# A change to a kernel

A Trainium2 kernel in raw Bass. Each change is traced through the code before it is run; then its result is given, and at the end why.

## The inputs

From the reference program:

~~~python
D_MODEL = 1024
BATCH = 1
SEQ = 512
DEPTH = 2
DEC_BATCH = 8
DEC_SEQ = 4
PAST_LEN = 2048
PAGE_SIZE = 128
N_MIXERS = 2
N_ATTN_LAYERS = (DEPTH + 1) // 2
N_CONV_LAYERS = DEPTH // 2
HEAD_DIM = 64
N_HEADS = D_MODEL // HEAD_DIM
N_KV_HEADS = 4
GQA_GROUP = N_HEADS // N_KV_HEADS
WINDOW = 128
BLOCK = WINDOW
WIN_BUF = min(WINDOW, PAST_LEN)
CONV_WIDTH = 31
D_CONV = D_MODEL
N_GROUPS = 4
EXPERTS_PER_GROUP = 8
N_EXPERTS = N_GROUPS * EXPERTS_PER_GROUP
TOP_K_IN_GROUP = 2
D_EXPERT = D_MODEL // 4
EPS = 1e-6
NEG_INF = -1e30
kernel_name = 'hybrid_swa_sink_conformer_hmoe_step'
_drawn_inputs = setup_inputs
def setup_inputs(seed: int = 0) -> dict:
    key = jax.random.key(seed)
    ks = jax.random.split(key, 32)
    f32 = jnp.float32
    def nrm(k, shape, scale):
        return jax.random.normal(k, shape, f32) * scale
    qkv_out = (N_HEADS + 2 * N_KV_HEADS) * HEAD_DIM
    return {
        'x_prompt': nrm(ks[0], (BATCH, SEQ, D_MODEL), 1.0),
        'x_sample': nrm(ks[1], (DEC_BATCH, DEC_SEQ, D_MODEL), 1.0),
        'cache_k': nrm(ks[2], (N_ATTN_LAYERS, DEC_BATCH, WIN_BUF, N_KV_HEADS, HEAD_DIM), 1.0),
        'cache_v': nrm(ks[3], (N_ATTN_LAYERS, DEC_BATCH, WIN_BUF, N_KV_HEADS, HEAD_DIM), 1.0),
        'state_conv': nrm(ks[4], (N_CONV_LAYERS, DEC_BATCH, CONV_WIDTH - 1, D_CONV), 1.0),
        'w_qkv': nrm(ks[5], (N_ATTN_LAYERS, D_MODEL, qkv_out), D_MODEL ** -0.5),
        'w_o': nrm(ks[6], (N_ATTN_LAYERS, N_HEADS * HEAD_DIM, D_MODEL), (N_HEADS * HEAD_DIM) ** -0.5),
        'attn_sinks': nrm(ks[7], (N_ATTN_LAYERS, N_HEADS), 0.5),
        'w_pw1': nrm(ks[8], (N_CONV_LAYERS, D_MODEL, 2 * D_CONV), D_MODEL ** -0.5),
        'b_pw1': nrm(ks[9], (N_CONV_LAYERS, 2 * D_CONV), 0.02),
        'w_dw': nrm(ks[10], (N_CONV_LAYERS, CONV_WIDTH, D_CONV), CONV_WIDTH ** -0.5),
        'b_dw': nrm(ks[11], (N_CONV_LAYERS, D_CONV), 0.02),
        'conv_ln_g': 1.0 + nrm(ks[12], (N_CONV_LAYERS, D_CONV), 0.02),
        'conv_ln_b': nrm(ks[13], (N_CONV_LAYERS, D_CONV), 0.02),
        'w_pw2': nrm(ks[14], (N_CONV_LAYERS, D_CONV, D_MODEL), D_CONV ** -0.5),
        'b_pw2': nrm(ks[15], (N_CONV_LAYERS, D_MODEL), 0.02),
        'norm_mix_g': 1.0 + nrm(ks[16], (DEPTH, D_MODEL), 0.02),
        'norm_ffn_g': 1.0 + nrm(ks[17], (DEPTH, D_MODEL), 0.02),
        'w_group_router': nrm(ks[18], (DEPTH, D_MODEL, N_GROUPS), D_MODEL ** -0.5),
        'b_group_router': nrm(ks[19], (DEPTH, N_GROUPS), 0.01),
        'w_expert_router': nrm(ks[20], (DEPTH, D_MODEL, N_EXPERTS), D_MODEL ** -0.5),
        'b_expert_router': nrm(ks[21], (DEPTH, N_EXPERTS), 0.01),
        'w_gate': nrm(ks[22], (DEPTH, N_EXPERTS, D_MODEL, D_EXPERT), D_MODEL ** -0.5),
        'w_up': nrm(ks[23], (DEPTH, N_EXPERTS, D_MODEL, D_EXPERT), D_MODEL ** -0.5),
        'w_down': nrm(ks[24], (DEPTH, N_EXPERTS, D_EXPERT, D_MODEL), D_EXPERT ** -0.5),
        'final_norm_g': 1.0 + nrm(ks[25], (D_MODEL,), 0.02),
    }
def setup_inputs(seed=0):
    import zlib
    import numpy as np
    out = dict(_drawn_inputs(seed))
    spreads = {}
    factors = {}
    for name, (base, spread) in spreads.items():
        noise = np.random.default_rng([zlib.crc32(name.encode()), seed]).standard_normal(out[name].shape)
        drawn = base * np.exp(spread * noise) if base else spread * noise
        out[name] = jnp.asarray(drawn.astype(out[name].dtype))
    for name, factor in factors.items():
        out[name] = (out[name] * factor).astype(out[name].dtype)
    return out
~~~

## The kernel

This version passes the check below. Parts that the changes do not touch are left out, as marked.

~~~python
from contextlib import ExitStack
import numpy as np
import concourse.bass as bass
from concourse import mybir
from concourse.alu_op_type import AluOpType as ALU
F32 = mybir.dt.float32
F32R = mybir.dt.float32r
I32 = mybir.dt.int32
U32 = mybir.dt.uint32
ACT = mybir.ActivationFunctionType
AX_X = mybir.AxisListType.X
ds = bass.ds
P = 128
D = 1024
KT = D // P
NP, NB, NQ = 512, 8, 4
NS = NB * NQ
T = NP + NS
TH = T // 2
NT = 5
H, HKV, DH = 16, 4, 64
G4 = H // HKV
WIN = 128
CW = 31
HIST = CW - 1
SEG = HIST + NQ
UW = HIST + NP + NB * SEG
NG, EG, NE = 4, 8, 32
NR = NG + NE
F = 256
CAP = 80
CHUNKS = -(-T // CAP)
PAIRS = 2 * T
FAR = 1.0e6
LOW = -3.0e38
HIDE = 1.0e31
EPS = 1e-6
RING = 3
V_MIX, V_FFN, V_BA, V_BG, V_BDW, V_LNG, V_LNB, V_BPW2, V_DW = 0, 2, 4, 5, 6, 7, 8, 9, 10
NV = V_DW + CW
PE_TAPS = 3
ACT_TAPS = 8
END_TAPS = 10
def rows_of(t):
    return P if t < 4 else NS
class Steps:
    def __init__(self, eng, sem, start=0):
        self.eng, self.sem, self.start, self.n = eng, sem, start, 0
    def wait_before_last(self):
        self.eng.wait_ge(self.sem, self.start + self.n - 1)
    def done(self, ins):
        ins.then_inc(self.sem, 1)
        self.n += 1
    def wait(self):
        self.eng.wait_ge(self.sem, self.start + self.n)
    def link(self, ins):
        self.done(ins)
        self.wait()
def after(eng, sem, n):
    if not (isinstance(n, int) and n <= 0):
        eng.wait_ge(sem, n)
def settle(eng, sem):
    eng.sem_inc(sem, 1)
def hybrid_step(nc, x_prompt, x_sample, cache_k, cache_v, state_conv, w_qkv, w_o, attn_sinks,
                w_pw1, b_pw1, w_dw, b_dw, conv_ln_g, conv_ln_b, w_pw2, b_pw2, norm_mix_g, norm_ffn_g,
                w_group_router, b_group_router, w_expert_router, b_expert_router,
                w_gate, w_up, w_down, final_norm_g,
                y_prompt, y_sample, k_prompt, v_prompt, conv_prompt, k_sample, v_sample, conv_sample):
    ctx = ExitStack()
    def sb(name, shape, dt=F32):
        return ctx.enter_context(nc.sbuf_tensor(name, shape, dt))
    in_use = []
    def sem(name):
        in_use.append(nc.alloc_semaphore(name))
        return in_use[-1]
    def semaphores_back():
        nc.clear_and_free_semaphores(in_use)
        in_use.clear()
        nc.all_engine_barrier()
    with ctx:
        ps = ctx.enter_context(nc.psum_tensor("ps", [P, 8, 512], F32))
        x_T = sb("x_T", [P, KT, T])
        at = {}
        at["h_T"] = nc.sbuf_base
        h_T = sb("h_T", [P, KT, T])
        at["ring"] = nc.sbuf_base
        ring = sb("ring", [P, RING, 6144])
        wring = sb("wring", [P, 2, KT, P])
        at["A"] = nc.sbuf_base
        areaA = sb("areaA", [P, KT * T])
        at["B"] = nc.sbuf_base
        areaB = sb("areaB", [P, KT * UW])
        at["C"] = nc.sbuf_base
        areaC = sb("areaC", [P, KT * T])
        areaS = sb("areaS", [P, 5120])
        ident = sb("ident", [P, P])
        ones = sb("ones", [P, P])
        before = sb("before", [P, P])
        slot_no = sb("slot_no", [P, P])
        chan = sb("chan", [P, KT, NV])
        w_route = sb("w_route", [P, KT, NG + NE])
        small = sb("small", [P, 160])
        idx = sb("idx", [P, 12], U32)
        h_rows = nc.dram_tensor("h_rows", [T, D], F32, kind="Internal").ap()
        pair_rows = nc.dram_tensor("pair_rows", [PAIRS, D], F32, kind="Internal").ap()
        def halves(name, shape, area, first=0):
            return nc.alloc_sbuf_tensor_at(name, shape, F32R, offset=at[area] + 4 * first)
        w_halves_C = halves("w_halves_C", [P, 2, 2, KT, P], "C")
        w_halves_A = halves("w_halves_A", [P, 2, 2, KT, P], "A")
        x_halves = halves("x_halves", [P, 2, KT, T], "ring", 9728)
        down_halves = halves("down_halves", [P, 2, 2, D], "h_T")
        hid_halves = halves("hid_T_halves", [P, 2, 2, CAP], "A", 4032)
        qkv_operand = (x_halves[:, 0], x_halves[:, 1])
        back_operand = (halves("x_high", [P, KT, T], "h_T")[:, :, :], halves("x_low", [P, KT, T], "B", 2048)[:, :, :])
        h_flat = h_T[:, :, :].rearrange("p k t -> p (k t)")
        q_T = areaA[:, :].rearrange("p (k t) -> p k t", t=T)
        c_T = q_T
        o_T = areaC[:, :].rearrange("p (k t) -> p k t", t=T)
        v_rows = areaS[:, 2752:2752 + NT * 256].rearrange("p (t n) -> p t n", t=NT)
        k_T = areaS[:, 4032:4032 + 2 * T].rearrange("p (m t) -> p m t", m=2)
        state_rows = areaA[0:4 * HIST, 0:2048].rearrange("p (i n) -> p i n", i=2)
        eps_col = small[:, 0:1]
        alibi = areaB[:, 0:H * 256].rearrange("p (h s) -> p h s", h=H)
        sink8, sink_row = areaB[:, 4096:4112], small[0:1, 16:32]
        scratch = ring[:, :, :].rearrange("p s n -> p (s n)")
        s_key_rows = scratch[:, 0:2048].rearrange("p (b n) -> p b n", b=NB)
        s_val_rows = scratch[:, 2048:4096].rearrange("p (b n) -> p b n", b=NB)
        s_keys_T = scratch[:, 4096:6144].rearrange("p (b m s) -> p b m s", b=NB, m=2)
        NK = WIN + NS
        s_bias = scratch[:, 6144:6144 + NB * NK].rearrange("p (b s) -> p b s", b=NB)
        s_q_new = scratch[:, 7424:7424 + KT * NS].rearrange("p (b k t) -> p b k t", b=NB, k=KT)
        s_pick, s_sink_col, s_row = scratch[0:H, 7680:7808], small[0:H, 32:33], small[:, 34:36]
        s_sink8 = small[:, 36:37]
        half = lambda a: a.rearrange("p (c t) -> p c t", c=2)
        x_prompt2 = x_prompt.rearrange("b t d -> (b t) d")
        x_sample2 = x_sample.rearrange("b t d -> (b t) d")
        ring_gate = lambda s: ring[:, s, 0:2048].rearrange("p (k f) -> p k f", f=F)
        ring_up = lambda s: ring[:, s, 2048:4096].rearrange("p (k f) -> p k f", f=F)
        ring_down = lambda s: ring[:, s, 4096:6144].rearrange("p (k n) -> p k n", n=D)
        columns_landed = {}
        def columns(w, at):
            return w.rearrange("(k p) n -> p k n", p=P)[:, :, ds(at, P)]
        def first_columns(sp, name, w, at):
            columns_landed[name] = [nc.alloc_semaphore(f"{name}_weights_landed{s}") for s in range(2)]
            for s in range(2):
                sp.dma_start(wring[:, s], columns(w, at[s])).then_inc(columns_landed[name][s], 16)
        gateup_landed, down_landed = {}, {}
        route_landed = {}
        b_rows = small[:, 84:84 + NR]
        route_scaled = {}
        def load_gateup(sp, l, e, s):
            sp.dma_start(ring_gate(s), w_gate[l, e].rearrange("(k p) f -> p k f", p=P)).then_inc(gateup_landed[l][s], 16)
            sp.dma_start(ring_up(s), w_up[l, e].rearrange("(k p) f -> p k f", p=P)).then_inc(gateup_landed[l][s], 16)
        def load_down(sp, l, e, s):
            sp.dma_start(ring_down(s), w_down[l, e].rearrange("(k p) n -> p k n", p=P)).then_inc(down_landed[l][s], 16)
        w_v = areaB[:, 4352:6400].rearrange("p (k n) -> p k n", k=KT)
        qk_landed, v_landed = [sem(f"qk_weights_landed{s}") for s in range(2)], sem("v_weights_landed")
        w_q = w_qkv[0][:, 0:1024].rearrange("(k p) (m a i c) -> m a i p k c", p=P, m=2, a=2, i=G4)
        def load_queries(sp, j):
            for a in range(2):
                sp.dma_start(wring[:, j % 2, :, a * DH:(a + 1) * DH], w_q[j // 4, a, j % 4]).then_inc(qk_landed[j % 2], 16)
        def load_stage():
            x_in = areaS[:, :].rearrange("p (t d) -> p t d", t=NT)
            vals = areaA[0:NV, 0:D]
            landed = [sem(f"x_landed{t}") for t in range(NT)]
            vals_landed = sem("vals_landed")
            const_step = sem("const_step")
            turned = sem("x_turned")
            copied = sem("x_copied")
            with nc.Block() as block:
                @block.sync
                def _(sp):
                    for t in range(NT):
                        src = x_prompt2[t * P:(t + 1) * P, :] if t < 4 else x_sample2
                        sp.dma_start(x_in[0:rows_of(t), t, :], src).then_inc(landed[t], 16)
                    sp.dma_start(w_v, w_qkv[0][:, 1280:1536].rearrange("(k p) n -> p k n", p=P)).then_inc(v_landed, 16)
                @block.scalar
                def _(act):
                    one = lambda a: a.rearrange("(a n) -> a n", a=1)
                    rows = [(V_MIX, norm_mix_g), (V_FFN, norm_ffn_g), (V_BA, b_pw1.rearrange("l (a n) -> (l a) n", a=2)),
                            (V_BDW, b_dw), (V_LNG, conv_ln_g), (V_LNB, conv_ln_b), (V_BPW2, b_pw2), (V_DW, w_dw[0])]
                    for at, src in rows:
                        act.dma_start(vals[at:at + src.shape[0], :], src).then_inc(vals_landed, 16)
                @block.gpsimd
                def _(gp):
                    c = Steps(gp, const_step)
                    c.done(gp.memset(ident[:, :], 0.0))
                    c.done(gp.memset(ones[:, :], 1.0))
                    c.done(gp.memset(eps_col, EPS))
                    c.done(gp.iota(slot_no[:, :], [[1, P]], base=0, channel_multiplier=0,
                                   allow_small_or_imprecise_dtypes=True))
                    c.wait()
                    c.done(gp.affine_select(ident[:, :], ident[:, :], [[-1, P]], ALU.not_equal, 1.0,
                                            base=0, channel_multiplier=1))
                    c.link(gp.affine_select(before[:, :], ones[:, :], [[1, P]], ALU.is_gt, 0.0,
                                            base=0, channel_multiplier=-1))
                @block.tensor
                def _(pe):
                    pe.wait_ge(const_step, 6)
                    for t in range(NT):
                        r, b = rows_of(t), 2 * (t % 3)
                        pe.wait_ge(landed[t], 16)
                        if t >= 3:
                            pe.wait_ge(copied, t - 2)
                        for k in range(KT):
                            mm = pe.transpose(ps[:, b + k // 4, (k % 4) * P:(k % 4) * P + r],
                                              x_in[0:r, t, k * P:(k + 1) * P], ident[0:r, 0:r])
                        mm.then_inc(turned, 1)
                    pe.wait_ge(vals_landed, 8 * 16)
                    for k in range(KT):
                        mm = pe.transpose(ps[:, 7, k * NV:(k + 1) * NV], vals[:, k * P:(k + 1) * P], ident[0:NV, 0:NV])
                    mm.then_inc(turned, 1)
                @block.vector
                def _(v):
# ... lines 215 to 227 left out
                def _(sp):
                    if prefetch:
                        prefetch(sp)
# ... lines 231 to 248 left out
        def scale_row(v, gain, scaled, k):
            v.scalar_tensor_tensor(h_T[:, k, :], x_T[:, k, :], chan[:, k, gain:gain + 1], rstd,
                                   ALU.mult, ALU.mult).then_inc(scaled, 1)
# ... lines 252 to 267 left out
            def high(self, act, s, n):
                act.wait_ge(self.landed[s], self.step * n + self.step)
                after(act, self.projected[s], n)
                nc.scalar.activation(self.w[:, s, 0], wring[:, s], ACT.Copy).then_inc(self.high_ready[s], 1)
            def low(self, v, s, n):
                v.wait_ge(self.high_ready[s], n + 1)
                v.tensor_tensor(self.w[:, s, 1], wring[:, s], self.w[:, s, 0].bitcast(F32), ALU.subtract).then_inc(self.ready[s], 1)
            def x_high(self, source, k):
                nc.scalar.activation(self.x[0][:, k, :], source[:, k, :], ACT.Copy).then_inc(self.x_high_ready, 1)
            def x_low(self, eng, source, k):
                eng.wait_ge(self.x_high_ready, k + 1)
                eng.tensor_tensor(self.x[1][:, k, :], source[:, k, :], self.x[0][:, k, :].bitcast(F32),
                                  ALU.subtract).then_inc(self.x_ready[k % 2], 1)
# ... lines 281 to 309 left out
            head_of_row = np.full(P, -1)
            for r in range(P):
                g, j = r // 32, r % 32 // 4
                if j // 4 == g // 2:
                    head_of_row[r] = G4 * g + j % G4
            pick = (np.arange(H)[:, None] == head_of_row[None, :]).astype(np.float32)
            row_vals = np.stack([np.arange(P) % NQ, np.where(head_of_row >= 0, -8.0 * 2.0 ** (-8.0 * (head_of_row + 1) / H), 0.0)],
                                axis=1).astype(np.float32)
            pick_dram = nc.inline_tensor(pick, "head_pick").ap()
            row_dram = nc.inline_tensor(row_vals, "row_values").ap()
            with nc.Block() as block:
                @block.gpsimd
                def _(gp):
                    for k in range(0, KT, 2):
                        cols.x_low(gp, h_T, k)
                    c = Steps(gp, tables)
                    c.link(gp.iota(dist, [[-1, 2 * P]], base=WIN, channel_multiplier=1,
                                   allow_small_or_imprecise_dtypes=True))
                    c.link(gp.affine_select(dist, dist, [[-1, 2 * P]], ALU.is_ge, HIDE, base=WIN, channel_multiplier=1))
                    c.link(gp.affine_select(dist, dist, [[1, 2 * P]], ALU.is_gt, HIDE, base=0, channel_multiplier=-1))
                    for h in range(H):
                        c.done(gp.tensor_scalar(alibi[:, h, :], dist, -8.0 * 2.0 ** (-8.0 * (h + 1) / H), None, ALU.mult))
                    d = Steps(gp, masks)
                    d.done(gp.iota(s_dist[:, 0:WIN], [[-1, WIN]], base=WIN, channel_multiplier=0,
                                   allow_small_or_imprecise_dtypes=True))
                    d.done(gp.iota(s_dist[:, WIN:NK], [[0, NB], [-1, NQ]], base=0, channel_multiplier=0,
                                   allow_small_or_imprecise_dtypes=True))
                    d.wait()
                    gp.wait_ge(sink_landed, 64)
                    d.link(gp.tensor_scalar(s_dist, s_dist, s_row[:, 0:1], None, ALU.add))
                    hidden = s_bias[:, 0, :]
                    d.done(gp.tensor_scalar(hidden[:, 0:WIN], s_dist[:, 0:WIN], float(WIN), HIDE, ALU.is_ge, ALU.mult))
                    d.link(gp.tensor_scalar(hidden[:, WIN:NK], s_dist[:, WIN:NK], 0.0, HIDE, ALU.is_lt, ALU.mult))
                    d.link(gp.tensor_tensor(s_dist, s_dist, hidden, ALU.add))
                    d.done(gp.tensor_copy(s_bias[:, :, 0:WIN], s_dist[:, 0:WIN].unsqueeze(1).to_broadcast([P, NB, WIN])))
                    d.link(gp.tensor_copy(s_bias[:, :, WIN:NK], s_dist[:, WIN:NK].unsqueeze(1).to_broadcast([P, NB, NS])))
                    for t in range(NQ):
                        view = s_bias[:, :, WIN:NK].rearrange("p b (c t) -> p b c t", t=NQ)[:, :, :, t]
                        d.done(gp.affine_select(view, view, [[1, NB], [-1, NB]], ALU.is_equal, HIDE,
                                                base=0, channel_multiplier=0))
                    d.wait()
                    d.link(gp.tensor_scalar(s_bias, s_bias, s_row[:, 1:2], None, ALU.mult))
                    c.wait()
                @block.sync
                def _(sp):
                    sp.dma_start(sink_row, attn_sinks).then_inc(sink_landed, 16)
                    sp.dma_start(s_pick, pick_dram).then_inc(sink_landed, 16)
                    sp.dma_start(s_sink_col, attn_sinks.rearrange("l h -> h l")).then_inc(sink_landed, 16)
                    sp.dma_start(s_row, row_dram).then_inc(sink_landed, 16)
                    sp.dma_start(s_key_rows, cache_k[0].rearrange("b s g d -> s b (g d)")).then_inc(cache_landed, 16)
                    for j in range(2, 8):
                        sp.wait_ge(cols.ready[j % 2], j // 2)
                        load_queries(sp, j)
                    for m in range(2):
                        sp.wait_ge(cols.ready[m], 4)
                        sp.dma_start(wring[:, m], columns(w_qkv[0], 1024 + m * P)).then_inc(qk_landed[m], 32)
                    sp.dma_start(s_val_rows, cache_v[0].rearrange("b s g d -> s b (g d)")).then_inc(vcache_landed, 16)
                @block.tensor
                def _(pe):
                    for s in range(2):
                        cols.multiply(pe, s, 0, first=s == 0)
                    pe.wait_ge(v_landed, 16)
                    for t in range(NT):
                        r, b = rows_of(t), 4 + t % 4
                        if t >= 4:
                            pe.wait_ge(v_kept, t - 3)
                        for k in range(KT):
                            mm = pe.matmul(ps[0:r, b, 0:256], h_T[:, k, t * P:t * P + r], w_v[:, k, :],
                                           start=(k == 0), stop=(k == KT - 1))
                        mm.then_inc(v_projected, 1)
                    pe.wait_ge(cache_landed, 16)
                    pe.wait_ge(v_kept, NT)
                    for b in range(NB):
                        for m in range(2):
                            n = 2 * b + m
                            mm = pe.transpose(ps[:, 4 + n // 4, (n % 4) * P:(n % 4 + 1) * P],
                                              s_key_rows[:, b, m * P:(m + 1) * P], ident[:, :])
                    mm.then_inc(keys_turned, 1)
                    with pe.Fori(1, 5) as n:
                        for s in range(2):
                            pe.wait_ge(kept[s], n)
                            cols.multiply(pe, s, n)
                @block.scalar
                def _(act):
                    def keep(n):
                        act.wait_ge(projected[0], n + 1)
                        nc.scalar.activation(half(q_T[:, ds(2 * n, 1), :].rearrange("p k t -> p (k t)")),
                                             ps[:, 0:2, 0:TH], ACT.Copy).then_inc(kept[0], 1)
                        for s in range(2):
                            cols.high(act, s, n + 1)
                    cols.high(act, 0, 0)
                    for k in range(KT):
                        act.wait_ge(scaled, k + 1)
                        cols.x_high(h_T, k)
                    cols.high(act, 1, 0)
                    keep(0)
                    act.wait_ge(keys_turned, 1)
                    nc.scalar.activation(s_keys_T.rearrange("p b m s -> p (b m s)"),
                                         ps[:, 4:8, :].rearrange("p c n -> p (c n)"), ACT.Copy).then_inc(keys_kept, 1)
                    with act.Fori(1, 4) as n:
                        keep(n)
                    act.wait_ge(projected[0], 5)
                    nc.scalar.activation(half(k_T[:, 0, :]), ps[:, 0:2, 0:TH], ACT.Copy).then_inc(kept[0], 1)
                    act.wait_ge(keys_kept, 1)
                @block.vector
                def _(v):
                    v.reciprocal(rstd, std).then_inc(inverted, 1)
                    v.wait_ge(inverted, 1)
                    cols.x_lows(v, h_T, lambda k: scale_row(v, V_MIX, scaled, k))
                    def keep(n):
                        cols.low(v, 0, n + 1)
                        v.wait_ge(projected[1], n + 1)
                        v.tensor_copy(half(q_T[:, ds(2 * n + 1, 1), :].rearrange("p k t -> p (k t)")),
                                      ps[:, 2:4, 0:TH]).then_inc(kept[1], 1)
                        cols.low(v, 1, n + 1)
                    keep(0)
                    for t in range(NT):
                        r, b = rows_of(t), 4 + t % 4
                        v.wait_ge(v_projected, t + 1)
                        v.tensor_copy(v_rows[0:r, t, :], ps[0:r, b, 0:256]).then_inc(v_kept, 1)
                    with v.Fori(1, 4) as n:
                        keep(n)
                    v.wait_ge(projected[1], 5)
                    v.tensor_copy(half(k_T[:, 1, :]), ps[:, 2:4, 0:TH]).then_inc(kept[1], 1)
        def prompt_attention_stage():
            q_blk = h_flat[:, 0:1024].rearrange("p (k t) -> p k t", k=KT)
            k_blk = h_flat[:, 1024:1536].rearrange("p (m s) -> p m s", m=2)
            p_T = h_flat[:, 1536:3584].rearrange("p (b j c q) -> p b j c q", b=2, j=G4, c=2)
            o_blk = areaB[:, 4352:5376]
            probs = areaS[:, 0:2048].rearrange("p (b h s) -> p b h s", b=2, h=G4)
            top, nbias, total, gap, inv = (areaB[:, 4112 + 16 * i:4128 + 16 * i] for i in range(5))
            slots_filled = sem("slots_filled")
            scored, topped, exped = sem("scored"), sem("topped"), sem("exped")
            probs_turned, probs_kept = sem("probs_turned"), sem("probs_kept")
            mixed, sunk, normed = sem("mixed"), sem("sunk"), sem("normed")
            o_turned, o_kept = sem("o_turned"), sem("o_kept")
            scores_seen = sem("scores_seen")
            top_step, norm_step = sem("top_step"), sem("norm_step")
            sunk_exped, total_taken = sem("sunk_exped"), sem("total_taken")
            sink_spread, sink_ready = sem("sink_spread"), sem("sink_ready")
            scores = lambda b: ps[:, 2 * b:2 * b + 2, :].rearrange("p c (h s) -> p (c h) s", s=256)
            turned = ps[:, 4:6, :].rearrange("p c (h s) -> p (c h) s", s=P)
            mix = ps[:, 6:8, :].rearrange("p c n -> p (c n)")
            NBLK = NP // P
            keys_of = lambda n: (slice(P, 2 * P), (1,)) if isinstance(n, int) and n == 0 else (slice(0, 2 * P), (0, 1))
            def blocks(eng, attend):
                attend(0, True, False)
                with eng.Fori(1, NBLK - 1) as n:
                    attend(n, False, False)
                attend(NBLK - 1, False, True)
            with nc.Block() as block:
                @block.gpsimd
                def _(gp):
                    gp.tensor_copy(s_q_new, q_T[:, :, NP:T].rearrange("p k (b t) -> p b k t", b=NB)).then_inc(s_q_ready, 1)
                    def fill(n, first):
                        for m in range(2):
                            if not first:
                                gp.wait_ge(scored, 4 * n + 2 * m - 2)
                            gp.tensor_copy(q_blk[:, 4 * m:4 * m + 4, :],
                                           q_T[:, 4 * m:4 * m + 4, ds(n * P, P)]).then_inc(slots_filled, 1)
                            gp.tensor_copy(k_blk[:, m, :], k_T[:, m, ds(n * P - P, 2 * P)]).then_inc(slots_filled, 1)
                    fill(1, True)
                    with gp.Fori(2, NBLK) as n:
                        fill(n, False)
                    gp.wait_ge(s_q_ready, 1)
                @block.tensor
                def _(pe):
                    pe.wait_ge(sink_landed, 16 * 4)
                    pe.matmul(mix[:, 0:H], ones[0:1, :], sink_row, start=True, stop=True)
                    pe.matmul(mix[:, H:H + 1], s_pick, s_sink_col, start=True, stop=True).then_inc(sink_spread, 1)
                    def score(n, g, early=False):
                        keys, _ = keys_of(n)
                        fixed = isinstance(n, int) and n in (0, NBLK - 1)
                        if fixed:
                            q, keys_at = q_T[:, :, n * P:(n + 1) * P], k_T[:, :, max(n * P - P, 0):(n + 1) * P]
                        else:
                            q, keys_at = q_blk, k_blk
                            if g % 2 == 0:
                                pe.wait_ge(slots_filled, 4 * (n - 1) + 2 * (g // 2) + 2)
                        after(pe, topped, 4 * n + g - 1)
                        lo = DH * (g % 2)
                        for j in range(G4):
                            mm = pe.matmul(scores(g % 2)[:, j, keys], q[lo:lo + DH, 4 * (g // 2) + j, :],
                                           keys_at[lo:lo + DH, g // 2, :], start=True, stop=True)
                        mm.then_inc(scored, 1)
                    def turn(n, g):
                        keys, halves = keys_of(n)
                        pe.wait_ge(exped, 4 * n + g + 1)
                        after(pe, probs_kept, 2 * (4 * n + g))
                        if g == 1:
                            after(pe, o_kept, n)
                        for j in range(G4):
                            for c in halves:
                                mm = pe.transpose(turned[:, 2 * j + c, :], probs[:, g % 2, j, c * P:(c + 1) * P], ident[:, :])
                        mm.then_inc(probs_turned, 1)
                    def mixing(n, g):
                        keys, halves = keys_of(n)
                        pe.wait_ge(probs_kept, 2 * (4 * n + g) + 2)
                        if g == 0:
                            pe.wait_ge(sink_ready, 1)
                            after(pe, normed, n)
                        for j in range(G4):
                            h = G4 * g + j
                            for c in halves:
                                rows = v_rows[:, ds(n - 1 + c, 1), g * DH:(g + 1) * DH].rearrange("p t d -> p (t d)")
                                mm = pe.matmul(mix[:, h * DH:(h + 1) * DH], p_T[:, g % 2, j, c, :], rows,
                                               start=(c == halves[0]), stop=(c == 1))
                        mm.then_inc(mixed, 1)
                    def turn_out(n):
                        pe.wait_ge(normed, n + 1)
                        pe.wait_ge(probs_kept, 2 * min(4 * n + 5, 4 * NBLK) if isinstance(n, int) else 2 * (4 * n + 5))
                        for k in range(KT):
                            mm = pe.transpose(turned[:, k, :], o_blk[:, k * P:(k + 1) * P], ident[:, :])
                        mm.then_inc(o_turned, 1)
                    def attend(n, first, last):
                        if first:
                            score(0, 0)
                            score(0, 1)
                            turn(0, 0)
                        score(n, 2)
                        mixing(n, 0)
                        if not first:
                            turn_out(n - 1)
                        score(n, 3)
                        turn(n, 1)
                        mixing(n, 1)
                        turn(n, 2)
                        if not last:
                            score(n + 1, 0)
                        mixing(n, 2)
                        turn(n, 3)
                        if not last:
                            score(n + 1, 1)
                        mixing(n, 3)
                        if not last:
                            turn(n + 1, 0)
                        else:
                            turn_out(n)
                    blocks(pe, attend)
                @block.scalar
                def _(act):
                    def exps(n, g):
                        keys, _ = keys_of(n)
                        act.wait_ge(topped, 4 * n + g + 1)
                        if g == 0:
                            after(act, total_taken, n)
                        for j in range(G4):
                            h = G4 * g + j
                            e = nc.scalar.activation(probs[:, g % 2, j, keys], probs[:, g % 2, j, keys], ACT.Exp,
                                                     bias=nbias[:, h:h + 1], scale=0.125,
                                                     accum_out=total[:, h:h + 1])
                        e.then_inc(exped, 1)
                    def keep(n, g):
                        _, halves = keys_of(n)
                        act.wait_ge(probs_turned, 4 * n + g + 1)
                        after(act, mixed, 4 * n + g - 1)
                        of = turned[:, 0:4, :].rearrange("p (j c) q -> p j c q", c=2)
                        nc.scalar.activation(p_T[:, g % 2, 0:2, halves[0]:2, :], of[:, :, halves[0]:2, :],
                                             ACT.Copy).then_inc(probs_kept, 1)
                    def attend(n, first, last):
                        if first:
                            exps(0, 0)
                        for g in range(HKV - 1):
                            exps(n, g + 1)
                            if g == HKV - 2:
                                act.wait_ge(sunk, n + 1)
                                nc.scalar.activation(gap, gap, ACT.Exp, scale=0.125).then_inc(sunk_exped, 1)
                            keep(n, g)
                        if not last:
                            exps(n + 1, 0)
                        keep(n, HKV - 1)
                    blocks(act, attend)
                @block.vector
                def _(v):
                    v.wait_ge(sink_spread, 1)
                    v.tensor_scalar(sink8, mix[:, 0:H], 8.0, None, ALU.mult).then_inc(sink_ready, 1)
                    v.tensor_scalar(s_sink8, mix[:, H:H + 1], 8.0, None, ALU.mult).then_inc(sink_ready, 1)
                    v.wait_ge(sink_ready, 2)
                    def tops(n, g):
                        keys, _ = keys_of(n)
                        v.wait_ge(scored, 4 * n + g + 1)
                        after(v, probs_turned, 4 * n + g - 1)
                        settle(v, scores_seen)
                        for j in range(G4):
                            h = G4 * g + j
                            t = v.tensor_tensor_reduce(out=probs[:, g % 2, j, keys], in0=scores(g % 2)[:, j, keys],
                                                       in1=alibi[:, h, keys], scale=1.0, scalar=sink8[:, h:h + 1],
                                                       op0=ALU.add, op1=ALU.max, accum_out=top[:, h:h + 1])
                        t.then_inc(top_step, 1)
                        v.wait_ge(top_step, 4 * n + g + 1)
                        hs = slice(G4 * g, G4 * g + G4)
                        v.tensor_scalar(nbias[:, hs], top[:, hs], -0.125, None, ALU.mult).then_inc(topped, 1)
                    def keep(n, g):
                        _, halves = keys_of(n)
                        v.wait_ge(probs_turned, 4 * n + g + 1)
                        after(v, mixed, 4 * n + g - 1)
                        of = turned[:, 4:8, :].rearrange("p (j c) q -> p j c q", c=2)
                        v.tensor_copy(p_T[:, g % 2, 2:4, halves[0]:2, :], of[:, :, halves[0]:2, :]).then_inc(probs_kept, 1)
                    def keep_out(n):
                        v.wait_ge(o_turned, n + 1)
                        v.tensor_copy(o_T[:, :, ds(n * P, P)], turned).then_inc(o_kept, 1)
                    def attend(n, first, last):
                        if first:
                            tops(0, 0)
                            tops(0, 1)
                        keep(n, 0)
                        tops(n, 2)
                        if not first:
                            keep_out(n - 1)
                        keep(n, 1)
                        tops(n, 3)
                        v.tensor_tensor(gap, sink8, top, ALU.subtract).then_inc(sunk, 1)
                        keep(n, 2)
                        v.wait_ge(exped, 4 * n + 4)
                        v.wait_ge(sunk_exped, n + 1)
                        v.tensor_tensor(total, total, gap, ALU.add).then_inc(total_taken, 1)
                        v.wait_ge(total_taken, n + 1)
                        v.reciprocal(inv, total).then_inc(norm_step, 1)
                        if not last:
                            tops(n + 1, 0)
                        keep(n, 3)
                        if not last:
                            tops(n + 1, 1)
                        v.wait_ge(norm_step, n + 1)
                        v.wait_ge(mixed, 4 * n + 4)
                        v.tensor_tensor(o_blk.rearrange("p (h d) -> p h d", h=H), mix.rearrange("p (h d) -> p h d", h=H),
                                        inv.unsqueeze(2).to_broadcast([P, H, DH]),
                                        ALU.mult).then_inc(normed, 1)
                        if last:
                            keep_out(n)
                    blocks(v, attend)
        def sample_attention_stage():
            probs = h_flat[:, NB * NK:2 * NB * NK].rearrange("p (b s) -> p b s", b=NB)
            p_T = h_flat[:, 2560:3584].rearrange("p (b r) -> p b r", b=NB)
            pn_T = areaS[0:NS, 0:1024].rearrange("p (b r) -> p b r", b=NB)
            o_twice = areaS[:, 1024:2048].rearrange("p (b a d) -> p b a d", b=NB, a=2)
            top, total, gap, inv, nbias = (small[:, 40 + 8 * i:48 + 8 * i] for i in range(5))
            k_out = areaS[:, 2048:2304]
            ks_out = areaS[0:NS, 2304:2560]
            step, scored = sem("sample_step"), sem("sample_scored")
            shifted, exped = sem("sample_shifted"), sem("sample_exped")
# ... lines 651 to 774 left out
                def _(gp):
                    for k in range(0, KT, 2):
                        cols.x_low(gp, operand, k)
                @block.tensor
                def _(pe):
                    def sums(k, s, first, last):
                        pe.wait_ge(squared, k + 1)
                        for c in range(2):
                            mm = pe.matmul(ps[:, 4 + c, 0:TH], ones[:, :], sq[:, s, c * TH:(c + 1) * TH],
                                           start=first, stop=last)
                        mm.then_inc(summed, 1)
                    for s in range(2):
                        cols.multiply(pe, s, 0, first=s == 0)
                    def turn(n):
                        for s in range(2):
                            pe.wait_ge(added[s], n)
                            cols.multiply(pe, s, n)
                            sums(2 * n + s - 2, s, isinstance(n, int) and n == 1 and s == 0, False)
# ... lines 793 to 803 left out
                    def scale(k):
                        v.tensor_tensor(operand[:, k, :], operand[:, k, :], ln_std, ALU.mult).then_inc(scaled, 1)
# ... lines 806 to 846 left out
        def conv_stage():
# ... lines 848 to 850 left out
            prod = areaS[:, 2592:2592 + NS * CW].rearrange("p (r w) -> p r w", w=CW)
            diag = areaS[:, 3584:3584 + 2 * PE_TAPS * P].rearrange("p (b w c) -> p b w c", b=2, w=PE_TAPS)
            end_diag = areaC[:, 3072:3072 + END_TAPS * P].rearrange("p (w c) -> p w c", w=END_TAPS)
            end_diag_ready = sem("end_diag_ready")
# ... lines 855 to 861 left out
            product_ready, product_added = sem("product_ready"), sem("product_added")
# ... lines 863 to 867 left out
            VEC_FIRST = PE_TAPS + ACT_TAPS
            VEC_STEPS = CW - VEC_FIRST + 1
# ... lines 870 to 873 left out
            with nc.Block() as block:
# ... lines 875 to 884 left out
                def _(pe):
# ... lines 886 to 891 left out
                    def value(k, ready=None):
                        pe.wait_ge(landed[0], 16 * k + 16)
                        after(pe, u_done, 2 * k)
                        matmul_block(pe, 0, h_T, ready).then_inc(val_done, 1)
                    def gate(k):
                        pe.wait_ge(landed[1], 16 * k + 16)
                        after(pe, sig_done, k)
                        matmul_block(pe, 1, h_T).then_inc(gate_done, 1)
                    def taps(k, b, early, final=False):
                        pe.wait_ge(diag_ready, k + 1)
                        pe.wait_ge(u_done, 2 * k + 2)
                        if not early:
                            pe.wait_ge(conv_done, k - 1)
                        for j in range(PE_TAPS):
                            mm = pe.matmul(acc(b), diag[:, b, j, :],
                                           u_T[:, ds(k, 1), j:j + NP].rearrange("p k n -> p (k n)"),
                                           start=(j == 0), stop=(j == PE_TAPS - 1 and not final))
                        if final:
                            pe.wait_ge(end_diag_ready, END_TAPS)
# ... lines 911 to 941 left out
                def _(act):
                    def diags(k, b):
                        for j in range(PE_TAPS):
                            d = nc.scalar.activation(diag[:, b, j, :], ident[:, :], ACT.Copy,
                                                     scale=chan[:, ds(k, 1), V_DW + j:V_DW + j + 1].rearrange("p k n -> p (k n)"))
                        d.then_inc(diag_ready, 1)
                    def sigmoid(k):
                        act.wait_ge(gate_done, k + 1)
                        after(act, u_done, 2 * k)
                        nc.scalar.activation(half(sig), ps[:, 2:4, 0:TH], ACT.Sigmoid,
                                             bias=chan[:, ds(k, 1), V_BG:V_BG + 1].rearrange("p k n -> p (k n)")).then_inc(sig_done, 1)
                    def multiply(k, first):
                        act.wait_ge(u_done, 2 * k + 2)
                        for m in range(ACT_TAPS):
                            if m >= 4:
                                act.wait_ge(product_added, (ACT_TAPS - 1) * k + max(m - 4, 1))
                            elif not first:
                                act.wait_ge(product_added, (ACT_TAPS - 1) * (k - 1) + m + 4)
                            nc.scalar.activation(products[:, m % 4, :], shifted(k, PE_TAPS + m), ACT.Copy,
                                                 scale=col(k, V_DW + PE_TAPS + m)).then_inc(product_ready, 1)
                    diags(0, 0)
                    sigmoid(0)
# ... lines 964 to 978 left out
                def _(v):
# ... lines 980 to 1016 left out
                    def conv(k, b, last):
# ... lines 1018 to 1024 left out
                        out = c_T[:, ds(k, 1), 0:NP].rearrange("p k n -> p (k n)")
                        v.wait_ge(product_added, (ACT_TAPS - 1) * (k + 1))
                        steps.link(v.scalar_tensor_tensor(out, acc2(b), col(k, V_BDW), product_sum[:, b], ALU.add, ALU.add))
                        if last:
# ... lines 1029 to 1037 left out
                def _(gp):
                    def samples(k):
# ... lines 1040 to 1052 left out
                        s.done(gp.tensor_tensor(out, out, col(k, V_BDW).to_broadcast([P, NS]), ALU.add))
                    def add(k, b, early):
                        if not early:
                            gp.wait_ge(conv_done, k - 1)
                        for m in range(1, ACT_TAPS):
                            gp.wait_ge(product_ready, ACT_TAPS * k + m + 1)
                            if m > 1:
                                gp.wait_ge(product_added, (ACT_TAPS - 1) * k + m - 1)
                            gp.tensor_tensor(product_sum[:, b], products[:, 0, :] if m == 1 else product_sum[:, b],
                                             products[:, m % 4, :], ALU.add).then_inc(product_added, 1)
# ... lines 1063 to 1105 left out
                def _(sp):
                    first_columns(sp, "w_pw2", w_pw2[0], (0, P))
                    sp.wait_ge(u_kept, 2)
                    sp.dma_start(conv_prompt[0, 0], tail).then_inc(u_stored, 16)
                    for b in range(NB):
                        sp.dma_start(conv_sample[0, b, HIST - NQ:HIST, :], fresh[NQ * b:NQ * b + NQ, :]).then_inc(u_stored, 16)
# ... lines 1112 to 1123 left out
        def part(n):
            off[0] += n
            return area_route[:, off[0] - n:off[0]]
# ... lines 1127 to 1139 left out
        final_gain, final_gain_landed = areaC[:, 3 * D:4 * D], nc.alloc_semaphore("final_gain_landed")
# ... lines 1141 to 1155 left out
        TABLE_STEPS = 4
        def table_matmuls(pe, table_made):
            for c in range(2 * NT):
                mm = pe.matmul(ps[0:CAP, 3, 256:256 + NE], match[:, c, :], tagged[c // NT][:, c % NT, :],
                               start=(c == 0), stop=(c == 2 * NT - 1))
            mm.then_inc(table_made, 1)
# ... lines 1162 to 1320 left out
            def __init__(self, i, c):
                self.i, self.c = i, c
                self.e, self.s, self.q = 3 * i + c, c % 3, i + c // 3
            def shift(self, d):
                return Nth(self.i, self.c + d)
# ... lines 1326 to 1343 left out
            def turn_rows(pe, s):
                for k in range(KT):
                    mm = pe.transpose(ps[:, k // 4, (k % 4) * P:(k % 4) * P + CAP], rows_in[0:CAP, s, k * P:(k + 1) * P], ident[0:CAP, 0:CAP])
                return mm
            def gate_and_up(pe, s, w):
                for a, wt in ((0, ring_gate(w)), (1, ring_up(w))):
                    for k in range(KT):
                        mm = pe.matmul(ps[0:CAP, 2, a * F:(a + 1) * F], rows_T[:, s, k, :], wt[:, k, :],
                                       start=(k == 0), stop=(k == KT - 1))
                return mm
            def turn_hidden(pe):
                for k in range(2):
                    mm = pe.transpose(ps[:, 3, k * P:k * P + CAP], hid[:, k * P:(k + 1) * P], ident[0:CAP, 0:CAP])
                return mm
            def down(pe, w):
                for k in range(2):
                    for c in range(2):
                        mm = pe.matmul(ps[0:CAP, 4 + c, :], hid_T[:, k, :], ring_down(w)[:, k, c * 512:(c + 1) * 512],
                                       start=(k == 0), stop=(k == 1))
                return mm
            def keep_turned(act, s):
                return nc.scalar.activation(rows_T[:, s], ps[:, 0:2, :].rearrange("p c (k r) -> p (c k) r", r=P)[:, :, 0:CAP], ACT.Copy)
            def silu_gate():
                return nc.scalar.activation(gated, ps[0:CAP, 2, 0:F], ACT.Silu)
            def keep_hidden_T():
                return nc.scalar.activation(hid_T, ps[:, 3, 0:F].rearrange("p (k r) -> p k r", k=2)[:, :, 0:CAP], ACT.Copy)
            def fill_idx(gp, s, e, sem_, of, at):
                gp.tensor_copy(idx[0:CAP, at + s:at + s + 1], of[:, ds(e, 1)]).then_inc(sem_, 1)
            def gather(gp, s):
                settle(gp, pool_settled)
                return gp.indirect_dma_start(rows_in[0:CAP, s, :], None, h_rows, bass.IndirectOffsetOnAxis(idx[0:CAP, s:s + 1], 0),
                                             bounds_check=T - 1, oob_is_err=False)
            def scatter(gp, s):
                settle(gp, pool_settled)
                return gp.indirect_dma_start(pair_rows, bass.IndirectOffsetOnAxis(idx[0:CAP, 3 + s:4 + s], 0), rows_out[0:CAP, s, :],
                                             None, bounds_check=PAIRS - 1, oob_is_err=False)
# ... lines 1380 to 1410 left out
                    def fetch(x):
                        after(gp, gathered[x.s], 16 * x.q)
                        fill_idx(gp, x.s, x.e, tok_ready, tok_of, 0)
                        after(gp, turned, x.e - 2)
                        gp.wait_ge(tok_ready, x.e + 1)
                        gather(gp, x.s).then_inc(gathered[x.s], 16)
                    def store(x):
                        after(gp, scattered[x.s], 16 * x.q)
                        fill_idx(gp, x.s, x.e, pair_ready, pair_of, 3)
                        gp.wait_ge(pair_ready, x.e + 1)
                        gp.wait_ge(out_kept, 2 * x.e + 2)
                        scatter(gp, x.s).then_inc(scattered[x.s], 16)
# ... lines 1423 to 1437 left out
                    def turn(x, first):
                        pe.wait_ge(gathered[x.s], 16 * x.q + 16)
                        if not first:
                            pe.wait_ge(turned_kept, x.e)
                        turn_rows(pe, x.s).then_inc(turned, 1)
                    def hidden(x):
                        pe.wait_ge(hid_ready, x.e + 1)
                        turn_hidden(pe).then_inc(hid_turned, 1)
                    def out(x):
                        pe.wait_ge(hid_kept, x.e + 1)
                        pe.wait_ge(down_split, x.e + 1)
                        after(pe, out_kept, 2 * x.e)
                        down_in_halves(pe).then_inc(down_done, 1)
# ... lines 1451 to 1468 left out
                    def turned_rows(x):
                        act.wait_ge(turned, x.e + 1)
                        keep_turned(act, x.s).then_inc(turned_kept, 1)
                    def hidden(x):
                        act.wait_ge(hid_turned, x.e + 1)
                        nc.scalar.activation(hid_halves[:, 0], turned_hid_T, ACT.Copy).then_inc(hid_high, 1)
                    def down_high_half(x):
                        act.wait_ge(down_landed[l][x.s], 16 * x.q + 16)
                        after(act, down_done, x.e)
                        nc.scalar.activation(down_halves[:, 0], ring_down(x.s), ACT.Copy).then_inc(down_high, 1)
                    def out(x):
                        act.wait_ge(down_done, x.e + 1)
                        after(act, scattered[x.s], 16 * x.q)
                        nc.scalar.activation(rows_out[0:CAP, x.s, 0:512], ps[0:CAP, 4, :], ACT.Copy).then_inc(out_kept, 1)
# ... lines 1483 to 1499 left out
                    def out(x):
                        v.wait_ge(down_done, x.e + 1)
                        after(v, scattered[x.s], 16 * x.q)
                        v.tensor_copy(rows_out[0:CAP, x.s, 512:D], ps[0:CAP, 5, :]).then_inc(out_kept, 1)
# ... lines 1504 to 1540 left out
                def _(sp):
                    def body(e, n, j):
                        sp.wait_ge(o["idle"], n + 1)
                        for dst, src in ((ring_gate(0), w_gate), (ring_up(0), w_up)):
                            sp.dma_start(dst, src[l, ds(e, 1)].rearrange("e (k p) f -> p (e k) f", p=P)).then_inc(o["landed"], 16)
                        sp.dma_start(ring_down(0), w_down[l, ds(e, 1)].rearrange("e (k p) n -> p (e k) n", p=P)).then_inc(o["landed"], 16)
                    over(sp, body)
# ... lines 1548 to 1562 left out
                    def table(j):
                        pe.wait_ge(o["match_ready"], j + 1)
                        table_matmuls(pe, o["table_made"])
# ... lines 1566 to 1597 left out
                    def body(e, n, j):
                        v.wait_ge(o["silued"], n + 1)
                        v.tensor_tensor(hid, gated, ps[0:CAP, 2, F:2 * F], ALU.mult).then_inc(o["hid_ready"], 1)
                        v.wait_ge(o["down_done"], n + 1)
                        v.tensor_copy(rows_out[0:CAP, 0, 512:D], ps[0:CAP, 5, :]).then_inc(o["out_kept"], 1)
# ... lines 1603 to 1613 left out
            def load_pairs(sp):
                by_choice = pair_rows.rearrange("(c t) n -> t c n", c=2)
                for t in range(NT):
                    r = rows_of(t)
                    sp.dma_start(pairs[0:r, t], by_choice[t * P:t * P + r]).then_inc(landed[t], 16)
# ... lines 1619 to 1623 left out
                    def _(sp):
                        load_pairs(sp)
                        sp.dma_start(state_rows, state_conv[0].rearrange("(i b) r n -> (b r) i n", i=2)).then_inc(state_landed, 16)
                        first_columns(sp, "pw1", w_pw1[0], (0, D))
# ... lines 1628 to 1647 left out
                        def mix(t):
                            r = rows_of(t)
                            v.wait_ge(first_scaled, t + 1)
                            v.scalar_tensor_tensor(x_rows[0:r, t, :], pairs[0:r, t, 1, :], weight[0:r, NT + t:NT + t + 1],
                                                   x_rows[0:r, t, :], ALU.mult, ALU.add).then_inc(mixed, 1)
# ... lines 1653 to 1706 left out
                        def add_up(t):
                            r = rows_of(t)
                            v.wait_ge(turned, t + 1)
                            v.scalar_tensor_tensor(x_rows[0:r, t, :], pairs[0:r, t, 1, :], weight[0:r, NT + t:NT + t + 1],
                                                   banks(t)[0:r].rearrange("p c n -> p (c n)"), ALU.mult, ALU.add).then_inc(summed, 1)
# ... lines 1712 to 1730 left out
        state_landed = nc.alloc_semaphore("state_landed")
        kv_stored = nc.alloc_semaphore("kv_stored")
# ... lines 1733 to 1753 left out
_INS = ["x_prompt", "x_sample", "cache_k", "cache_v", "state_conv", "w_qkv", "w_o", "attn_sinks",
# ... lines 1755 to 1757 left out
_OUTS = [(1, NP, D), (NB, NQ, D), (1, 1, WIN, HKV, DH), (1, 1, WIN, HKV, DH), (1, 1, HIST, D),
         (1, NB, WIN, HKV, DH), (1, NB, WIN, HKV, DH), (1, NB, HIST, D)]
def kernel(**inputs):
# ... lines 1761 to 1764 left out
    for name in _INS:
        a = np.ascontiguousarray(inputs[name])
        arrays[f"in_{name}"] = a
        args.append(nc.dram_tensor(f"in_{name}", a.shape, mybir.dt.from_np(a.dtype), kind="ExternalInput").ap())
    for i, shape in enumerate(_OUTS):
        args.append(nc.dram_tensor(f"out_{i}", shape, F32, kind="ExternalOutput").ap())
# ... lines 1771 to 1774 left out
~~~

## The check

Each version is built for the chip and then run in the instruction-level simulator with its race detector on. The run must end, and the outputs must be finite and agree with the reference within bounds. A version can fail by a data race, a semaphore race, a deadlock, NaN or inf, wrong values, a read of memory that it has not written, or a refusal by the build. The simulator fills memory that was never written with NaN and refuses most reads of bytes that still belong to an earlier tile.

## Change 1, to the kernel above

~~~diff
--- before.py
+++ after.py
@@ -38,8 +38,8 @@
 RING = 3
 V_MIX, V_FFN, V_BA, V_BG, V_BDW, V_LNG, V_LNB, V_BPW2, V_DW = 0, 2, 4, 5, 6, 7, 8, 9, 10
 NV = V_DW + CW
-PE_TAPS = 3
-ACT_TAPS = 8
+PE_TAPS = 2
+ACT_TAPS = 9
 END_TAPS = 10
 def rows_of(t):
     return P if t < 4 else NS
@@ -477,7 +477,7 @@
                     pe.wait_ge(sink_landed, 16 * 4)
                     pe.matmul(mix[:, 0:H], ones[0:1, :], sink_row, start=True, stop=True)
                     pe.matmul(mix[:, H:H + 1], s_pick, s_sink_col, start=True, stop=True).then_inc(sink_spread, 1)
-                    def score(n, g, early=False):
+                    def score(n, g):
                         keys, _ = keys_of(n)
                         fixed = isinstance(n, int) and n in (0, NBLK - 1)
                         if fixed:
~~~

### Trace

1. Hunks in order.
   - Hunk 1: `PE_TAPS` goes 3 to 2 and `ACT_TAPS` goes 8 to 9. This touches `diag` and its matmuls into `acc(b)`, the `products` slots (`m % 4`), `product_sum`, and every count on `product_ready` and `product_added`.
   - Hunk 2: `score(n, g, early=False)` loses `early`. No buffer or semaphore is named.

2. Do the taps still cover the window? PE takes taps 0 and 1. ACT takes `PE_TAPS + m` for m = 0..8, so taps 2..10. `VEC_FIRST = PE_TAPS + ACT_TAPS` is 11 as before, and `VEC_STEPS` stays 31 - 11 + 1 = 21. No tap is lost or doubled on the printed lines. The end-tap lines are left out.

3. Does `diag` still fit its view? It covers areaS columns 3584 to 3584 + 2*2*128 = 4096, where it ended at 4352 before. `diags` writes j = 0, 1 and `taps` reads j = 0, 1. The PSUM group has `start=(j == 0)`, and stop at j = 1 unless `final`. The smaller region is written in full before `diag_ready` reaches k+1.

4. Pool's counts: `add` runs m = 1..8, giving 8 increments per channel block. It waits `product_ready` at `9k + m + 1`, and ACT makes 9 increments per block. For k = 0: m = 1 waits 2, m = 8 waits 9. For k = 1: m = 1 waits 11, m = 8 waits 18. `product_added` is awaited at `8k + m - 1`. DVE's `v.wait_ge(product_added, (ACT_TAPS - 1) * (k + 1))` asks 8, 16, up to 64. These follow the constants.

5. Slot reuse inside one block: `products[:, m % 4, :]` has four slots.
   - m = 4 reuses slot 0 after `8k + 1`, the add that read product 0.
   - m = 5 reuses slot 1 after `8k + 1`, whose add read product 1.
   - m = 6 and 7 wait `8k + 2` and `8k + 3`, the adds of products 2 and 3.
   - m = 8 is new. It reuses slot 0 and waits `8k + 4`, the add of product 4.
   
   Within a block each overwrite follows its reader.

6. Slot reuse between blocks: `elif not first: act.wait_ge(product_added, (ACT_TAPS - 1) * (k - 1) + m + 4)`. The `m + 4` names the last occupant of slot m in the previous block. With 8 taps, slots 0..3 ended holding products 4..7, so this was exact. With 9 taps, slot 0 ends holding product 8.
   - k = 1, m = 0 waits product_added >= 0 + 4. The add reading product 8 is the 8th, so the wait needed would be 8.
   - m = 1, 2, 3 wait 5, 6, 7, and slots 1..3 hold products 5, 6, 7: exact.
   - A middle block, k = 4, m = 0 waits 28, while the last reader of slot 0 raises the count to 32.
   - The last, k = 7, waits 52 against a needed 56.

   The value 4 was already demanded before ACT wrote product 8, so the new wait adds nothing.

7. Does another wait order ACT's write after Pool's eighth add? `multiply` also has `act.wait_ge(u_done, 2 * k + 2)`. That says u for block k is made. It covers Pool's reads only if the vector queue makes u(k) after `conv(k - 1)`, which waits 8k. That loop is left out. The printed evidence points to lookahead: `taps` and `add` wait only `conv_done, k - 1`, so block k runs while conv of k-1 is open, with two halves of `product_sum` and `acc(b)`. `sigmoid` waits on `gate_done` and `u_done`, and `diags` has no wait in its printed body; none of their printed waits names `product_added`. ACT and Pool are independent engines, as the Trainium skill says, ordered only through semaphores.

8. Consequence: ACT may write block k's product 0 into slot 0 while Pool still owes up to four adds of block k-1, the last of which reads that slot. It is a write-after-read between ScalarE and GpSimd. Pool would then add the wrong product if late, so a wrong value could follow, but the unordered access comes first.

9. Hunk 2: the printed calls are `score(0, 0)`, `score(0, 1)`, `score(n, 2)`, `score(n, 3)`, `score(n + 1, 0)` and `score(n + 1, 1)`. None passes `early`, and the body never reads it. The change is inert.

10. Weighing: one place fails, slot 0 of `products` across a block boundary, first at k = 1. A possible rescue is a hidden vector order that makes u(k) after conv(k-1). The forecast is a data race in the convolution stage.

Verdict before the run: it fails with a data race (chance of passing: 9 in 100).

### Result

The version failed with a data race.

~~~text
RaceCondition: Single-core race (core 0)
WRITE(areaC) without proper synchronization with prior op READ(areaC) which is Pool instruction #219, but this WRITE is only synchronized with Pool instructions through #215.
Prior Instruction I-5915 :  PL TensorTensor wait:S[product_added]>=7 out=[dt.float32@areaC_set+2048:[[4352, 128], [1, 512]]] in=[dt.float32@areaC_set+2048:[[4352, 128], [1, 512]], dt.float32@areaC_set:[[4352, 128], [1, 512]]] op=AluOpType.add  update:S[product_added]++1
Current Instruction I-4667 : ACT Activation out=[dt.float32@areaC_set:[[4352, 128], [1, 512]]] in=[dt.float32@areaB_set:R[Activation_tmp_4657][[6512, 128], [1, 512]], 0, dt.float32@chan_set:R[Activation_tmp_4665][[328, 128], [1, 1]], 0] func=ActivationFunctionType.Copy  update:S[product_ready]++1
~~~

## Trying a fix

Step 6 found this. Pool's #219, which waits `product_added` >= 7, is block 0's add with m = 8. The message stops at #215, four adds earlier: m = 4, exactly what `m + 4` demands. At areaC offset 0, the ACT write targets slot 0.

~~~diff
--- before.py
+++ after.py
@@ -957,5 +957,5 @@
                                 act.wait_ge(product_added, (ACT_TAPS - 1) * k + max(m - 4, 1))
                             elif not first:
-                                act.wait_ge(product_added, (ACT_TAPS - 1) * (k - 1) + m + 4)
+                                act.wait_ge(product_added, (ACT_TAPS - 1) * (k - 1) + m + 4 * ((ACT_TAPS - 1 - m) // 4))
                             nc.scalar.activation(products[:, m % 4, :], shifted(k, PE_TAPS + m), ACT.Copy,
                                                  scale=col(k, V_DW + PE_TAPS + m)).then_inc(product_ready, 1)
~~~

The term becomes 8, 5, 6 and 7 for m = 0..3, so each slot waits for its last reader. Pool's eighth add needs only products already issued in the previous block, and m = 3 already awaited the seventh, so no cycle appears. The in-block waits hold. The remaining risk is an assumption about three or eight taps in a left-out line, or a second race hidden by the first; a pass is likely. Chance of passing: 90 in 100.

The patched version passed the check.

The run confirms the new term in the simulator; the patched version was not run on a chip. It cures the fault and keeps both hunks. Only the overlap of ACT's slot 0 write with Pool's eighth add was the race. Adds 5 to 7 read other slots, but a wait for the eighth add covers them too, and ACT's writes to slots 1 to 3, which come after that wait, now also follow the eighth add. "needs only products already issued" is too narrow: `add` also waits on `product_added` and, unless `early`, on `conv_done`. No run tested hunk 2 alone.

## Why change 1 failed

The rule, from the code and the message, is that an overwrite must be ordered after the slot's last reader, here by its own wait or by another. Before the change `ACT_TAPS = 8` protected these lines: slots 0 to 3 ended with products 4 to 7, which is what `m + 4` names. The Trainium skill says engines synchronise only through semaphores, so a chip is exposed too: Pool could add the wrong product. The corruption itself was not run.

The trace in hindsight. The forecast was right, and step 6 decided it. Step 7 rested on left-out vector lines and inferred lookahead from `conv_done, k - 1`; the result settles that no hidden wait reached Pool's eighth add. The closing of steps 3, 4 and 9 agrees with the patched version, which keeps `PE_TAPS = 2`, `ACT_TAPS = 9` and the same count formulas, and passes. Step 2's cover of all taps also rested on unseen vector lines.

To carry over. When a count of items cycling through a fixed set of slots changes, recompute for every slot which item occupies it last and whether some wait orders the overwrite across the loop boundary after that item's reader. An expression such as `m + 4` may hold only when the count is 8.
